# A change to a kernel

A Trainium2 kernel in raw Bass. Each change is traced through the code before it is run; then its result is given, and at the end why.

## The inputs

From the reference program:

~~~python
D_MODEL = 1024
BATCH = 1
SEQ = 512
DEPTH = 1
HEAD_DIM = 64
SWA_Q_HEADS = 8
SWA_KV_HEADS = 2
SWA_GROUP = SWA_Q_HEADS // SWA_KV_HEADS
WINDOW = 128
DIFF_HEADS = 4
DIFF_V_DIM = 2 * HEAD_DIM
SWA_WIDTH = SWA_Q_HEADS * HEAD_DIM
DIFF_WIDTH = DIFF_HEADS * DIFF_V_DIM
MIX_WIDTH = SWA_WIDTH + DIFF_WIDTH
QA_COLS = SWA_Q_HEADS * HEAD_DIM
KA_COLS = SWA_KV_HEADS * HEAD_DIM
VA_COLS = SWA_KV_HEADS * HEAD_DIM
QB_COLS = DIFF_HEADS * 2 * HEAD_DIM
KB_COLS = DIFF_HEADS * 2 * HEAD_DIM
VB_COLS = DIFF_HEADS * DIFF_V_DIM
IN_COLS = QA_COLS + KA_COLS + VA_COLS + QB_COLS + KB_COLS + VB_COLS
IN_SPLITS = (QA_COLS, QA_COLS + KA_COLS, QA_COLS + KA_COLS + VA_COLS,
             QA_COLS + KA_COLS + VA_COLS + QB_COLS,
             QA_COLS + KA_COLS + VA_COLS + QB_COLS + KB_COLS)
Q_BLOCK = 128
D_FF = 4 * D_MODEL
CONV_WIDTH = 3
EPS = 1e-6
N_HEADS = 16
ATTN_WIDTH = N_HEADS * HEAD_DIM
KV_LATENT = 128
IDX_HEADS = 8
IDX_DIM = 64
TOPK_MAX = 256
RNN_WIDTH = 1024
def setup_inputs(seed=0):
    out = dict(first_inputs(seed))
    for name, value in second_inputs(seed + 1).items():
        if name != "x":
            out[name + "_2"] = value
    return out
def setup_inputs(seed=0):
    import zlib
    import numpy as np
    out = dict(_drawn_inputs(seed))
    spreads = {}
    factors = {'diff_lq1': 8.0,
     'conv_b': 2.714,
     'norm_gain_2': 6.655,
     'b_merge_2': 37.799,
     'kv_norm_gain_2': 8.0,
     'idx_ln_gain_2': 8.0,
     'idx_ln_bias_2': 8.0,
     'conv_b_2': 24.26,
     'b_rg_a_2': 64.0,
     'b_rg_x_2': 64.0,
     'final_norm_gain_2': 31.111}
    for name, (base, spread) in spreads.items():
        noise = np.random.default_rng([zlib.crc32(name.encode()), seed]).standard_normal(out[name].shape)
        drawn = base * np.exp(spread * noise) if base else spread * noise
        out[name] = __import__('jax').numpy.asarray(drawn.astype(out[name].dtype))
    for name, factor in factors.items():
        out[name] = (out[name] * factor).astype(out[name].dtype)
    return out
~~~

## The kernel

This version passes the check below. Parts that the changes do not touch are left out, as marked.

~~~python
from contextlib import ExitStack
import concourse.bass as bass
from concourse import mybir
F32 = mybir.dt.float32
F32R = mybir.dt.float32r
I32 = mybir.dt.int32
ALU = mybir.AluOpType
ACT = mybir.ActivationFunctionType
AX_X = mybir.AxisListType.X
P = 128
S = 512
D = 1024
DC = D // P
NB = S // P
# ... lines 15 to 54 left out
def build(nc, panels, xT, cols_in, lamv_in, wi_in, rgw_in, uk_in, uv_in, outT):
    spill = nc.dram_tensor("x2_spill", (P, DC, S), F32, kind="Internal").ap()
    with ExitStack() as ctx:
# ... lines 58 to 73 left out
        PROJ = at("PROJ", [P, 18, S], 96)
# ... lines 75 to 83 left out
        MR = at("MR", [P, S], 194)
        MSQ = at("MSQ", [P, DC, S], 96)
        Y1 = at("Y1", [P, DC, S], 142)
# ... lines 87 to 135 left out
        O512 = at("O512", [P, P], 203)
        O128 = at("O128", [P, P], 203.5)
# ... lines 138 to 142 left out
        PX = ctx.enter_context(nc.psum_tensor("PX", [P, 4, S], F32))
# ... lines 144 to 193 left out
        evac = sem("evac")
        consts = sem("consts")
        act_step = sem("act_step")
        dve_step = sem("dve_step")
        named = {}
        def once(name):
            if name not in named:
                named[name] = sem(name)
            return named[name]
# ... lines 203 to 236 left out
        def _(pool):
# ... lines 238 to 252 left out
            pool.memset(O512[:], 1.0 / 512).then_inc(consts, 1)
            pool.memset(O128[:], 1.0 / 128).then_inc(consts, 1)
# ... lines 255 to 267 left out
        def _(pe):
# ... lines 269 to 351 left out
                        pe.matmul(o, al, wh, start=False, stop=False)
                        mm = pe.matmul(o, ah, wl, start=False, stop=(half == 1 and c == 3))
                    if half == 1 and t < NB - 1:
                        mm.then_inc(once("dn_tile"), 1)
                mm.then_inc(panel_done, 1)
            def turn_back(norm, y, c, tiles):
                for t in tiles:
                    o = BANKS[norm][c][:, t * P:(t + 1) * P]
                    src = y[:, t, c * P:(c + 1) * P]
                    mm = pe.matmul(o, src, DG[:, t, :], start=True, stop=True)
                if NB - 1 in tiles:
                    mm.then_inc(once("tok_turned"), 1)
            def turn_all(norm, y, last_out):
                pe.wait_ge(once("tok_factor"), 4 * TURN[norm] + 2)
                for c in range(4):
                    turn_back(norm, y, c, (0, 1))
                pe.wait_ge(once("tok_factor"), 4 * TURN[norm] + 3)
                for c in range(4):
                    turn_back(norm, y, c, (2,))
                turn_back(norm, y, 4, (0, 1, 2))
                last_out()
                turn_back(norm, y, 5, (0, 1, 2))
                pe.wait_ge(once("tok_factor"), 4 * TURN[norm] + 4)
                for c in range(6):
                    turn_back(norm, y, c, (3,))
            def turn_rest(norm, y, new):
                def chunk_done(c):
                    pe.wait_ge(once(new), c + 1)
                    turn_back(norm, y, 6 + c, range(NB))
                return chunk_done
            pe.wait_ge(consts, 3)
            pe.wait_ge(raw_in[0], 16)
            keep_warm(14)
            gemm_norm("in1", "n1", SQ1, "x1_split")
            def turn_values(t, bank):
                tile = 5 if t == 0 else 13 + t
                for b in range(NB):
                    mm = pe.transpose(PX[:, bank, b * P:(b + 1) * P], PROJ[:, tile, b * P:(b + 1) * P], IDN[:])
                mm.then_inc(once("v_turned"), 1)
            def fill_piece(n):
                k, piece = divmod(n, 8)
                m, quarter = divmod(piece, 4)
                p = FIRST["fill1"][0] + k
                s = p % 2
                if piece == 0:
                    pe.wait_ge(w_lo, p + 1)
                    if k >= 1:
                        pe.wait_ge(evac, p)
                elif piece == 4:
                    pe.wait_ge(once("fill1_out"), k + 1)
                for c in (2 * quarter, 2 * quarter + 1):
                    for w, x in ((WH, XH), (WH, XL), (WL, XH)):
                        mm = pe.matmul(PX[:, 2, :], w[:, s, c, m * P:(m + 1) * P], x[:, c, :],
                                       start=(c == 0 and w is WH and x is XH), stop=(c == DC - 1 and w is WL))
                if piece == 3:
                    mm.then_inc(once("fill1_half"), 1)
                elif piece == 7:
                    mm.then_inc(panel_done, 1)
                elif n in (44, 45):
                    mm.then_inc(once("x1_free"), 1)
            def out_pass(o, p, t, c, c0, xh_first=False):
                s = p % 2
                wh, wl = (w[:, s].rearrange("p a b -> p (a b)")[:, (c - c0) * S:(c - c0 + 1) * S] for w in (WH, WL))
                xh, xl = (x[:, c, t * P:(t + 1) * P] for x in (XH, XL))
                pe.matmul(o, xh, wh, start=(c == c0), stop=False)
                pe.matmul(o, xl, wh, start=False, stop=False)
                return pe.matmul(o, xh, wl, start=False, stop=(c == c0 + 3))
            def low_piece(n):
                t, half = divmod(n, 2)
                p = FIRST["out1"][0] + t // 4
# ... lines 422 to 434 stand in the diff
                p = FIRST["out1"][0] + 2
                if c == 4:
                    pe.wait_ge(w_lo, p + 1)
                    pe.wait_ge(once("att_logits"), 62 if tiles[0] == 0 else 64)
                pe.wait_ge(once("mix_split"), c + 1)
                for t in tiles:
                    mm = out_pass(PG[:, t, :], p, t, c, 4)
                return mm
            def swa_scores(w):
                j, qb = divmod(w, NB)
                if w >= 2:
                    pe.wait_ge(once("att_logits"), 2 * w - 2)
                for m in range(2):
                    rows = slice(m * HD, (m + 1) * HD)
                    keys = slice(max(qb - 1, 0) * P, (qb + 1) * P)
                    mm = pe.matmul(PG[:, 2 * (w % 2) + m, 0:P if qb == 0 else 256], PROJ[rows, j, qb * P:(qb + 1) * P],
                                   PROJ[rows, 4, keys], start=True, stop=True)
                mm.then_inc(once("att_s"), 1)
            def diff_scores(w):
                h, qb = divmod(w - 16, NB)
                if qb == 0:
                    pe.wait_ge(evac, FIRST["fill1"][0] + (1, 3, 5, 6)[h])
                pe.wait_ge(once("att_logits"), 2 * w - 2)
                n = (qb + 1) * P
                for m in range(2):
                    rows = slice(m * HD, (m + 1) * HD)
                    mm = pe.matmul(PG[:, 2 * (w % 2) + m, 0:n], PROJ[rows, 6 + h, qb * P:(qb + 1) * P],
                                   PROJ[rows, 10 + h, 0:n], start=True, stop=True)
                mm.then_inc(once("att_s"), 1)
            def att_turn(w):
                qb = w % NB
                pe.wait_ge(once("att_probs"), w + 1)
                if w >= 1:
                    pe.wait_ge(once("att_copied"), w)
                if w < 16:
                    for m in range(2):
                        for b in range(1 if qb == 0 else 2):
                            to = m * 256 + (P if qb == 0 else b * P)
                            mm = pe.transpose(PX[:, 0, to:to + P], PD[w % 3][:, m, b * P:(b + 1) * P], IDN[:])
                else:
                    for kb in range(qb + 1):
                        mm = pe.transpose(PX[:, 0, kb * P:(kb + 1) * P], PD[w % 3][:, 0, kb * P:(kb + 1) * P], IDN[:])
                mm.then_inc(once("att_turned"), 1)
            def swa_pv(j):
                pe.wait_ge(once("att_copied"), NB * j + NB)
                if j == 0:
                    pe.wait_ge(once("v_copied"), 1)
                else:
                    pe.wait_ge(once("swa_out"), j)
                for kb in range(NB):
                    n = 256 if kb < NB - 1 else P
                    for m in range(2):
                        rows = slice(m * HD, (m + 1) * HD)
                        mm = pe.matmul(PX[rows, 3, kb * P:kb * P + n], VA[:, kb, rows], PTW[:, j % 2, m, kb * 256:kb * 256 + n],
                                       start=(kb == 0), stop=(kb == NB - 1), skip_group_check=True)
                mm.then_inc(once("swa_pv"), 1)
            def mix_sums(k):
                tiles = range(4) if k == 0 else [3 + k]
                if k == 0:
                    pe.wait_ge(consts, 9)
# ... lines 495 to 503 stand in the diff
                pe.wait_ge(once("att_copied"), 16 + NB * h + NB)
                if h == 0:
                    pe.wait_ge(once("swa_out"), 4)
                else:
                    pe.wait_ge(once("diff_out"), h)
                for kb in range(NB):
                    mm = pe.matmul(PX[:, 3, kb * P:], VB[:, h, kb, :], PTD[:, h % 2, kb, kb * P:],
                                   start=(kb == 0), stop=(kb == NB - 1), skip_group_check=True)
                mm.then_inc(once("diff_pv"), 1)
            fill_piece(0)
            fill_piece(1)
            pe.wait_ge(evac, FIRST["in1"][0] + 3)
            swa_scores(0)
            swa_scores(1)
            turn_values(0, 1)
            for w in range(32):
                if w + 2 < 16:
                    swa_scores(w + 2)
                elif w + 2 < 32:
                    diff_scores(w + 2)
                if w < 23:
                    fill_piece(2 * w + 2)
                    fill_piece(2 * w + 3)
                elif w < 31:
                    low_piece(2 * (w - 23))
                    low_piece(2 * (w - 23) + 1)
                else:
                    high_chunk(4, (0, 1))
                att_turn(w)
                if w % NB == 0 and w >= NB:
                    swa_pv(w // NB - 1) if w <= 16 else diff_pv(w // NB - 5)
                if w in (9, 10, 16, 17):
                    t = {9: 1, 10: 2, 16: 3, 17: 4}[w]
                    pe.wait_ge(evac, FIRST["fill1"][0] + (2 if t < 3 else 4))
                    pe.wait_ge(once("v_copied"), t)
                    turn_values(t, 1)
                if w >= 18 and w % NB == 2:
# ... lines 541 to 548 stand in the diff
            pe.wait_ge(w_lo, p + 1)
            for t in range(NB):
                if t == 1:
                    pe.wait_ge(evac, p - 1)
                if t == 3:
                    pe.wait_ge(evac, p)
                o = PX[:, (0, 2, 3)[t], :] if t < 3 else PG[:, 0, :]
                for c in range(4, DC):
                    mm = out_pass(o, p, t, c, 4)
                mm.then_inc(once("y1_tile") if t < 3 else panel_done, 1)
            turn_all("n2", Y4, lambda: pe.wait_ge(evac, FIRST["out1"][0] + 4))
            def unit_turn(pre, src, u, qb, maps):
                pe.wait_ge(once(pre + "_probs"), u + 1)
                if u >= 1:
                    pe.wait_ge(once(pre + "_copied"), u)
                for m in range(maps):
                    for kb in range(qb + 1):
                        mm = pe.transpose(PX[:, m, kb * P:(kb + 1) * P], src[u % 3][:, m, kb * P:(kb + 1) * P], IDN[:])
                mm.then_inc(once(pre + "_turned"), 1)
            gemm_norm("up0", "n3", SQY, "x2_split", chunk_done=turn_rest("n2", Y4, "x2_new"))
            gemm("up1")
            for q, nxt in enumerate(["up2", "up3", None, None]):
                pe.wait_ge(once("a_lo"), 8 * (q + 1))
                for k in range(4):
                    down_panel(q, k)
                if nxt:
                    gemm(nxt)
            turn_all("n4", F4, lambda: pe.wait_ge(evac, FIRST["dn3"][0] + 4))
            def w_idx():
                pe.wait_ge(once("wi_split"), 1)
                for c in range(DC):
                    o = PX[0:8, 0, :]
                    pe.matmul(o, WIH[:, c, :], XH[:, c, :], start=(c == 0), stop=False)
                    pe.matmul(o, WIL[:, c, :], XH[:, c, :], start=False, stop=False)
                    mm = pe.matmul(o, WIH[:, c, :], XL[:, c, :], start=False, stop=(c == DC - 1))
                mm.then_inc(once("wx_ready"), 1)
            def kv_sums():
                pe.wait_ge(evac, FIRST["in2a"][0] + 1)
                pe.matmul(PX[:, 3, :], O128[:], CKV[:, 1, :], start=True, stop=True).then_inc(once("ln_mean"), 1)
                pe.wait_ge(once("kv_sq"), 1)
                pe.matmul(PX[:, 1, :], O128[:], CSQ[:, 0, :], start=True, stop=True).then_inc(once("kv_sum"), 1)
            def ln_sums():
                pe.wait_ge(once("ln_sq"), 1)
                pe.matmul(PX[:, 2, :], O128[:], CSQ[:, 1, :], start=True, stop=True).then_inc(once("ln_sum"), 1)
            def turns():
                pe.wait_ge(once("wxt"), 1)
                pe.wait_ge(once("ln_x"), 1)
                for b in range(NB):
                    mm = pe.transpose(PX[:, 3, b * 8:(b + 1) * 8], WXT[0:8, b * P:(b + 1) * P], IDN[0:8, 0:8])
                mm.then_inc(once("wx_turned"), 1)
            def idx_scores(u):
                qb, j = u // IDX_HEADS + 1, u % IDX_HEADS
                n = (qb + 1) * P
                rows = slice((j % 2) * HD, (j % 2) * HD + HD)
                if u == 0:
                    pe.wait_ge(once("idx_split"), 2)
                if u == 3:
                    pe.wait_ge(once("idx_split"), 3)
                if u >= 4:
                    pe.wait_ge(once("idx_relu"), u - 3)
                qh, ql = (q[rows, j // 2, qb * P:(qb + 1) * P] for q in (QIH, QIL))
                pe.matmul(PX[:, u % 4, 0:n], qh, KIH[rows, 0:n], start=True, stop=False)
                pe.matmul(PX[:, u % 4, 0:n], qh, KIL[rows, 0:n], start=False, stop=False)
                pe.matmul(PX[:, u % 4, 0:n], ql, KIH[rows, 0:n], start=False, stop=True).then_inc(once("idx_s"), 1)
            p0 = FIRST["in2a"][0]
            acc = once("n5_acc")
            one_panel(p0, p0 % 2, ready=(once("x3_split"), 0), chunk_done=turn_rest("n4", F4, "x3_new"))
            one_panel(p0 + 1, (p0 + 1) % 2,
                      quarter_done=lambda: mean_square("n5", [(acc, 1, SQF[:, 0, :]), (acc, 1, SQF[:, 1, :])]))
            kv_sums()
# ... lines 619 to 638 left out
            def filler(u):
# ... lines 640 to 648 left out
                elif piece == 4:
# ... lines 650 to 656 left out
                elif piece == 7:
# ... lines 658 to 729 left out
        def _(act):
# ... lines 731 to 756 left out
            def factor(name, dst, bank=1, count=1):
                if name != "n6":
                    act.preload_act_table_set("natural_log")
                act.wait_ge(once(name + "_sum"), count)
                step_(act.activation(dst, PX[:, bank, :], ACT.Ln, bias=EPST))
                act.wait_ge(act_step, step_.n)
                act.activation(dst, dst, ACT.Exp, scale=-0.5).then_inc(once(name + "_r"), 1)
# ... lines 764 to 783 left out
            def split(name, ready, src, cname=None, dst=XH, tiles=range(DC)):
                for c in tiles:
                    if ready is not None:
                        act.wait_ge(once(ready), c + 1)
                    if cname is None:
                        act.activation(dst[:, c, :], src[:, c, :], ACT.Copy).then_inc(once(name), 1)
                    else:
                        act.activation(dst[:, c, :], src[:, c, :], ACT.Copy, scale=col(cname, c)).then_inc(once(name), 1)
            for k in (1, 3):
                act.dma_start(XT[:, 2 * k:2 * k + 2, :], xT_chunks(k)).then_inc(loaded_x[k], 16)
            hi(0, 0, 0)
            act.wait_ge(loaded_c, 16)
            for k in range(4):
                act.wait_ge(loaded_x[k], 16)
                for c in (2 * k, 2 * k + 1):
                    act.activation(XH[:, c, :], XT[:, c, :], ACT.Copy, scale=col("attn_pre", c)).then_inc(once("x1_hi"), 1)
            hi(1, 1, 0)
            squares("n1", SQ1, XT)
            act.wait_ge(once("lam_dot"), 2)
            act.activation(LDOT, LDOT, ACT.Exp).then_inc(once("lam_exp"), 1)
            act.wait_ge(once("lru_abs"), 1)
            act.activation(SP[:, 8:16], SP[:, 0:8], ACT.Exp, scale=-1.0).then_inc(once("lru_exp"), 1)
            act.wait_ge(once("eps_set"), 1)
            factor("n1", R[:])
            for p in range(3):
                hi_ahead(p)
            def copy_values(t, bank):
                act.wait_ge(once("v_turned"), t + 1)
                dst = VA[:].rearrange("p a b -> p (a b)") if t == 0 else VB[:, t - 1].rearrange("p a b -> p (a b)")
                act.activation(dst, PX[:, bank, :], ACT.Copy).then_inc(once("v_copied"), 1)
            def att_exp(w):
                qb, s = w % NB, w % 3
                n = (qb + 1) * P if w >= 16 else P + 1 if qb == 0 else 257
                act.wait_ge(once("att_logits"), 2 * w + 2)
                for m in range(2):
                    ins = act.activation(PD[s][:, m, 0:n], PD[s][:, m, 0:n], ACT.Exp, bias=NM3[:, 2 * s + m:2 * s + m + 1],
                                         scale=-1.0, accum_out=DEN3[:, 2 * s + m:2 * s + m + 1])
                ins.then_inc(once("att_exp"), 1)
            def att_copy(w):
                qb = w % NB
                b = w // NB % 2
                if qb == 0 and w >= 2 * NB:
                    act.wait_ge(once("swa_pv") if w < 24 else once("diff_pv"), w // NB - 1 if w < 24 else w // NB - 5)
                act.wait_ge(once("att_turned"), w + 1)
                turned = PX[:, 0, :].rearrange("p (a b) -> p a b", b=256)
                if w < 16 and qb == 0:
                    ins = act.activation(PTW[:, b, :, 0:P], turned[:, :, P:256], ACT.Copy)
                elif w < 16:
                    ins = act.activation(PTW[:, b, :, qb * 256 - P:qb * 256 + P], turned, ACT.Copy)
                else:
                    ins = act.activation(PTD[:, b, 0:qb + 1, qb * P:(qb + 1) * P],
                                         PX[:, 0, 0:(qb + 1) * P].rearrange("p (a b) -> p a b", b=P), ACT.Copy)
                ins.then_inc(once("att_copied"), 1)
            def unit_copy(pre, dst, u, qb, maps):
                act.wait_ge(once(pre + "_turned"), u + 1)
                for m in range(maps):
                    ins = act.activation(dst(m, qb), PX[:, m, 0:(qb + 1) * P].rearrange("p (a b) -> p a b", b=P), ACT.Copy)
                ins.then_inc(once(pre + "_copied"), 1)
            def mix_square(k):
                act.wait_ge(once("diff_out") if k else once("swa_out"), k if k else 4)
                for c in range(4) if k == 0 else [3 + k]:
                    act.activation(MSQ[:, c, :], MIX[:, c, :], ACT.Square).then_inc(once("mix_sq"), 1)
            def mix_hi(k, tiles=None):
                for c in tiles or [3 + k]:
                    act.wait_ge(once("mix_y"), c + 1)
                    act.activation(XH[:, c, :], MIX[:, c, :], ACT.Copy).then_inc(once("mix_hi"), 1)
            copy_values(0, 1)
            att_exp(0)
            for w in range(32):
                if w + 1 < 32:
# ... lines 854 to 860 stand in the diff
                if w == 27:
                    hi_ahead(FIRST["out1"][0])
                if w == 31:
# ... lines 864 to 878 stand in the diff
            act.preload_act_table_set("sqrt_and_others")
            for t in range(NB):
                if t % 2 == 0:
                    act.wait_ge(*((once("y1_out"), 1) if t == 0 else (evac, FIRST["out1"][0] + 3)))
                half_squares("n2", Y4, t, 0, SQY)
            token_factors("n2", Y4, (evac, FIRST["out1"][0] + 4), SQY, FIRST["out1"][0] + 3)
            split("x2_hi", "x2_new", XT, "ffn_pre")
            squares("n3", SQY, XT)
            factor("n3", R[:])
            def up(q):
                p0 = FIRST[f"up{q}"][0]
                def conv0(c, k, b, p):
                    act.wait_ge(evac, p + 1)
                    for m in range(2):
                        ins = act.activation(C[:, b, m, :], U[:, b, m, :], ACT.Identity,
                                             bias=col("cb", k + 32 * m), scale=col("cw2", k + 32 * m))
                    ins.then_inc(once("conv0"), 1)
                def a_hi(c, n, b):
                    act.wait_ge(once("a_ready"), n)
                    act.activation(AH[:, q % 2, c, :] if isinstance(c, int) else
                                   AH[:, q % 2, bass.ds(c, 1), :].rearrange("p a n -> p (a n)"),
                                   Z[:, b, :], ACT.Copy).then_inc(once("a_hi"), 1)
                def tanh(n, b):
                    act.wait_ge(once("inner"), n)
                    act.activation(Z[:, b, :], Z[:, b, :], ACT.Tanh, scale=0.7978845608028654).then_inc(once("tanh"), 1)
                def panel(i, b, first):
                    p = i * 2 + (p0 + b)
                    c = i * 2 + b
                    n = c + 8 * q
                    act.wait_ge(panel_done, p + 1)
                    hi(None, (p0 + b) % 2, i + (p0 + b + 2) // 2)
                    conv0(c, n, b, p)
                    if not first:
                        a_hi(c - 1, n, 1 - b)
                    tanh(n + 1, b)
                panel(0, 0, True)
                panel(0, 1, False)
                with act.Fori(1, 4) as i:
                    panel(i, 0, False)
                    panel(i, 1, False)
                a_hi(7, 8 * q + 8, 1)
            up(0)
            up(1)
            hi_stage("dn0")
            up(2)
            hi_stage("dn1")
            up(3)
            hi_stage("dn2")
            p0 = FIRST["dn3"][0]
            act.preload_act_table_set("sqrt_and_others")
            for k in range(2):
                hi_ahead(p0 + k)
            for t in range(NB):
                if t % 2 == 0:
                    act.wait_ge(*((once("f_out"), 1) if t == 0 else (evac, p0 + 2)))
                half_squares("n4", F4, t, 0, SQF)
            hi_ahead(p0 + 2)
            token_factors("n4", F4, (evac, p0 + 4), SQF, p0 + 3)
            split("x3_hi", "x3_new", XT, "norm2")
            act.dma_start(WIR[:], wi_in).then_inc(loaded_wi, 16)
            squares("n5", SQF, XT)
            act.dma_start(spill, XT[:]).then_inc(spilled, 16)
            p0 = FIRST["in2a"][0]
            hi_ahead(p0)
            factor("n5", R[:])
            act.wait_ge(loaded_wi, 16)
            act.activation(WIH[:], WIR[:], ACT.Copy).then_inc(once("wi_hi"), 1)
            act.wait_ge(evac, p0 + 1)
            act.activation(CSQ[:, 0, :], CKV[:, 0, :], ACT.Square).then_inc(once("kv_sq"), 1)
            hi_ahead(p0 + 1)
            act.wait_ge(once("ln_x"), 1)
# ... lines 950 to 1087 left out
            for t in range(4):
                hi_ahead(p0 + t)
                split("m_hi", "m_ready", M2, tiles=(2 * t, 2 * t + 1))
# ... lines 1091 to 1093 left out
            factor("n6", R[:])
        @block.vector
        def _(dve):
# ... lines 1097 to 1107 left out
            def split(name, hi_name, src, cname=None, dh=XH, dl=XL, tiles=range(DC)):
                for c in tiles:
# ... lines 1110 to 1184 left out
            for d in (13, 11, 9, 7, 5, 3, 1):
                link(dve.tensor_tensor(SP[:, 16:24], SP[:, 16:24], SP[:, 8:16], ALU.mult))
                link(dve.tensor_scalar(SP[:, 16:24], SP[:, 16:24], 1.0 / d, None, ALU.add))
            link(dve.tensor_tensor(SP[:, 16:24], SP[:, 16:24], SP[:, 0:8], ALU.mult))
            link(dve.tensor_scalar(SP[:, 8:16], lru, -1.0, 0.0, ALU.mult, ALU.max))
            link(dve.scalar_tensor_tensor(out=SP[:, 0:8], in0=SP[:, 16:24], scalar=2.0, in1=SP[:, 8:16],
                                          op0=ALU.mult, op1=ALU.add))
            step_(dve.tensor_scalar(NEG_SP4, SP[:, 0:8], -4.0, None, ALU.mult))
            step_(dve.tensor_scalar(HALF_B, COL[:, COLS["b_rg_a"]:COLS["b_rg_a"] + 16], 0.5, None, ALU.mult))
            step_(dve.tensor_scalar(HALF_M, COL[:, COLS["b_merge"]:COLS["b_merge"] + 16], 0.5, None, ALU.mult))
            link(dve.tensor_scalar(POS_SP4, SP[:, 0:8], 4.0, None, ALU.mult))
            dve.wait_ge(once("n1_r"), 1)
            dve.wait_ge(once("q_scales"), 8)
            for k in range(3):
                dve.wait_ge(panel_done, k + 1)
                if k < 2:
                    for t in range(2):
                        ins = dve.scalar_tensor_tensor(out=PROJ[:, 2 * k + t, :], in0=PG[:, 2 * (k % 2) + t, :],
                                                       scalar=QSC[:, 2 * k + t:2 * k + t + 1], in1=R[:],
                                                       op0=ALU.mult, op1=ALU.mult)
                else:
                    ins = dve.tensor_tensor(two(PROJ, k), psum_of(k), rr(), ALU.mult)
                ins.then_inc(evac, 1)
            def att_logits(w):
                qb, s = w % NB, w % 3
                dve.wait_ge(once("att_s"), w + 1)
                if w >= 3:
                    dve.wait_ge(once("att_turned"), w - 2)
                n = (qb + 1) * P if w >= 16 else P if qb == 0 else 256
                if w < 16:
                    j = w // NB
                    dve.tensor_copy(PD[s][:, :, n:n + 1], NSK[:, 2 * j:2 * j + 2].rearrange("p (a b) -> p a b", b=1))
                for m in range(2):
                    if w < 16:
                        dist, first, slope = NDS[:, 256 - n:], NSK[:, 2 * j + m:2 * j + m + 1], SLOPES_1[PAIR_HEADS[j][m]]
                    else:
                        dist, first, slope = NECF[:, (3 - qb) * P:], 3e38, SLOPES_1[8 + w // NB - 4]
                    dve.tensor_tensor_reduce(out=PD[s][:, m, 0:n], in0=dist, in1=PG[:, 2 * (w % 2) + m, 0:n],
                                             scale=-slope, scalar=first, op0=ALU.add, op1=ALU.min,
                                             accum_out=NM3[:, 2 * s + m:2 * s + m + 1]).then_inc(once("att_logits"), 1)
            def att_probs(w):
                qb, s = w % NB, w % 3
                den = DEN3[:, 2 * s:2 * s + 2]
                dve.wait_ge(once("att_exp"), w + 1)
                link(dve.reciprocal(den, den))
                if w < 16:
                    n = P if qb == 0 else 256
                    for m in range(2):
                        ins = dve.tensor_scalar(PD[s][:, m, 0:n], PD[s][:, m, 0:n], den[:, m:m + 1], None, ALU.mult)
                else:
                    n = (qb + 1) * P
                    link(dve.tensor_scalar(RTL, den[:, 1:2], LAM, None, ALU.mult))
                    link(dve.tensor_scalar(PD[s][:, 1, 0:n], PD[s][:, 1, 0:n], RTL, None, ALU.mult))
                    ins = dve.scalar_tensor_tensor(out=PD[s][:, 0, 0:n], in0=PD[s][:, 0, 0:n], scalar=den[:, 0:1],
                                                   in1=PD[s][:, 1, 0:n], op0=ALU.mult, op1=ALU.subtract)
                ins.then_inc(once("att_probs"), 1)
            def fill1_out(k, m):
                tile = FILL_TILES[k][m]
                if m == 0:
                    dve.wait_ge(once("fill1_half"), k + 1)
                else:
                    dve.wait_ge(panel_done, FIRST["fill1"][0] + k + 1)
                if 6 <= tile < 10:
                    ins = dve.scalar_tensor_tensor(out=PROJ[:, tile, :], in0=PX[:, 2, :], scalar=SCALE / SLOPES_1[2 + tile],
                                                   in1=R[:], op0=ALU.mult, op1=ALU.mult)
                else:
                    ins = dve.tensor_tensor(PROJ[:, tile, :], PX[:, 2, :], R[:], ALU.mult)
                ins.then_inc(evac if m else once("fill1_out"), 1)
            def low_out(t):
                if t % 4 == 3:
# ... lines 1255 to 1261 stand in the diff
                dve.tensor_copy(MIX[:, j, :], PX[:, 3, :]).then_inc(once("swa_out"), 1)
            def mix_scale(k, tiles=None):
                dve.wait_ge(once("mix_r"), k + 1)
                for c in tiles or [3 + k]:
                    dve.scalar_tensor_tensor(out=MIX[:, c, :], in0=MIX[:, c, :],
                                             scalar=col("swa_out", c) if k == 0 else SUBLN,
                                             in1=MR[:], op0=ALU.mult, op1=ALU.mult).then_inc(once("mix_y"), 1)
            def mix_lo(k, tiles=None):
                for c in tiles or [3 + k]:
                    dve.wait_ge(once("mix_hi"), c + 1)
                    dve.tensor_tensor(XL[:, c, :], MIX[:, c, :], XH[:, c, :].bitcast(F32), ALU.subtract)\
                        .then_inc(once("mix_split"), 1)
            def diff_out(h):
                dve.wait_ge(once("diff_pv"), h + 1)
                dve.tensor_copy(MIX[:, 4 + h, :], PX[:, 3, :]).then_inc(once("diff_out"), 1)
            dve.wait_ge(once("distances"), 2)
            att_logits(0)
            att_logits(1)
            att_probs(0)
            for w in range(32):
                if w % 2 == 1 and w <= 23:
# ... lines 1283 to 1304 stand in the diff
            def first_half(norm):
                dve.wait_ge(once("tok_sum"), 8 * TURN[norm] + NB)
                dve.tensor_scalar(MSV, SSA, 1.0 / 1024, EPS, ALU.mult, ALU.add).then_inc(once("tok_half"), 1)
            def token_factor(norm, t):
                r = [RTK[:, 3 * t + k:3 * t + k + 1] for k in range(3)]
                if t == 0:
                    dve.wait_ge(once("tok_half"), TURN[norm] + 1)
                dve.wait_ge(once("tok_sum"), 8 * TURN[norm] + NB + t + 1)
                step_(dve.scalar_tensor_tensor(out=r[2], in0=SSB[:, t:t + 1], scalar=1.0 / 1024, in1=MSV[:, t:t + 1],
                                               op0=ALU.mult, op1=ALU.add))
                dve.wait_ge(once("tok_root"), 4 * TURN[norm] + t + 1)
                link(dve.reciprocal(r[0], MSR[:, t:t + 1]))
                link(dve.scalar_tensor_tensor(out=r[1], in0=r[0], scalar=r[2], in1=r[0], op0=ALU.mult, op1=ALU.mult))
                link(dve.tensor_scalar(r[1], r[1], -0.5, 1.5, ALU.mult, ALU.add))
                dve.tensor_scalar(DG[:, t, :], IDN[:], r[0], r[1], ALU.mult, ALU.mult).then_inc(once("tok_factor"), 1)
            p = FIRST["out1"][0] + 2
            dve.wait_ge(panel_done, p + 1)
            for k in range(2):
                dve.tensor_tensor(Y4[:, 2 * k:2 * k + 2, 0:S], PG[:, 2 * k:2 * k + 2, :], two(Y1, k), ALU.add)\
                    .then_inc(evac if k else once("y1_out"), 1)
            lo_ahead(p)
            for t in range(NB):
                if t < 3:
                    dve.wait_ge(once("y1_tile"), t + 1)
                else:
                    dve.wait_ge(panel_done, p + 2)
                dve.tensor_tensor(Y4[:, t, S:], PX[:, (0, 2, 3)[t], :] if t < 3 else PG[:, 0, :], PROJ[:, 14 + t, :], ALU.add)\
                    .then_inc(once("tok_y") if t < 3 else evac, 1)
                if t == 1:
                    first_half("n2")
                if t in (1, 2):
                    token_factor("n2", t - 1)
            token_factor("n2", 2)
            token_factor("n2", 3)
            def post(norm, cname, new, hi_name, lo_name, gain, ahead):
                for c in range(DC + 1):
                    if c < DC:
                        dve.wait_ge(once("tok_turned"), 8 * TURN[norm] + c + 1)
                        dve.scalar_tensor_tensor(out=XT[:, c, :], in0=BANKS[norm][c], scalar=col(cname, c),
                                                 in1=XT[:, c, :], op0=ALU.mult, op1=ALU.add).then_inc(once(new), 1)
                    if c >= 1:
                        k = c - 1
                        dve.wait_ge(once(hi_name), k + 1)
                        dve.scalar_tensor_tensor(out=XL[:, k, :], in0=XT[:, k, :], scalar=col(gain, k),
                                                 in1=XH[:, k, :].bitcast(F32), op0=ALU.mult, op1=ALU.subtract)\
                            .then_inc(once(lo_name), 1)
                lo_ahead(ahead)
            post("n2", "attn_post", "x2_new", "x2_hi", "x2_split", "ffn_pre", FIRST["out1"][0] + 3)
            add_pairs("n3", SQY, 3)
            dve.wait_ge(once("n3_r"), 1)
            def up(q):
                p0 = FIRST[f"up{q}"][0]
                def one(buf, c):
                    return buf[:, q % 2, c, :] if isinstance(c, int) else \
                        buf[:, q % 2, bass.ds(c, 1), :].rearrange("p a n -> p (a n)")
                def a_mult(n, b):
                    dve.wait_ge(once("tanh"), n)
                    link(dve.scalar_tensor_tensor(out=Z[:, b, :], in0=Z[:, b, :], scalar=1.0, in1=C[:, b, 0, :],
                                                  op0=ALU.add, op1=ALU.mult))
                    dve.scalar_tensor_tensor(out=Z[:, b, :], in0=Z[:, b, :], scalar=0.5, in1=C[:, b, 1, :],
                                             op0=ALU.mult, op1=ALU.mult).then_inc(once("a_ready"), 1)
                def a_lo(c, n, b):
                    dve.wait_ge(once("a_hi"), n)
                    dve.tensor_tensor(one(AL, c), Z[:, b, :], one(AH, c).bitcast(F32), ALU.subtract)\
                        .then_inc(once("a_lo"), 1)
                def panel(i, b, first):
                    p = i * 2 + (p0 + b)
                    c = i * 2 + b
                    n = c + 8 * q
                    dve.wait_ge(panel_done, p + 1)
                    dve.tensor_tensor(U[:, b], psum_of(p0 + b), rr(), ALU.mult).then_inc(evac, 1)
# ... lines 1376 to 1679 left out
            for t in range(4):
# ... lines 1681 to 1688 left out
                if t >= 1:
                    split("m_split", "m_hi", M2, tiles=(2 * t - 2, 2 * t - 1))
            split("m_split", "m_hi", M2, tiles=(6, 7))
# ... lines 1692 to 1764 left out
~~~

## The check

Each version is built for the chip and then run in the instruction-level simulator with its race detector on. The run must end, and the outputs must be finite and agree with the reference within bounds. A version can fail by a data race, a semaphore race, a deadlock, NaN or inf, wrong values, a read of memory that it has not written, or a refusal by the build. The simulator fills memory that was never written with NaN and refuses most reads of bytes that still belong to an earlier tile.

## Change 1, to the kernel above

~~~diff
--- before.py
+++ after.py
@@ -422,13 +422,16 @@
                 if half == 0:
                     if t % 4 == 0:
                         pe.wait_ge(w_lo, p + 1)
+                    if t == 1:
                         pe.wait_ge(evac, p)
-                    else:
-                        pe.wait_ge(once("low_out"), t - t // 4)
+                    elif t == 5:
+                        pe.wait_ge(evac, p)
+                    elif t >= 2:
+                        pe.wait_ge(once("low_out"), t - 1 - (t - 2) // 4)
                 for c in (2 * half, 2 * half + 1):
                     if t == 0:
                         pe.wait_ge(once("mix_split"), c + 1)
-                    mm = out_pass(PX[:, 2, :], p, t % 4, c, 0)
+                    mm = out_pass(PX[:, 1 + t % 2, :], p, t % 4, c, 0)
                 if half == 1:
                     mm.then_inc(panel_done if t % 4 == 3 else once("low_tile"), 1)
             def high_chunk(c, tiles):
@@ -495,9 +498,11 @@
                     pe.wait_ge(once("v_copied"), 5)
                 else:
                     pe.wait_ge(once("mix_r"), k)
+                if k == 3:
+                    pe.wait_ge(once("low_out"), 6)
                 for c in tiles:
                     pe.wait_ge(once("mix_sq"), c + 1)
-                    mm = pe.matmul(PX[:, 1, :], O512[:] if k == 0 else O128[:], MSQ[:, c, :], start=(c == tiles[0]),
+                    mm = pe.matmul(PX[:, 3 if k < 3 else 1, :], O512[:] if k == 0 else O128[:], MSQ[:, c, :], start=(c == tiles[0]),
                                    stop=(c == tiles[-1]))
                 mm.then_inc(once("mix_sum"), 1)
             def diff_pv(h):
@@ -541,8 +546,9 @@
                     mix_sums((w - 18) // NB)
             high_chunk(4, (2, 3))
             diff_pv(3)
-            high_chunk(5, range(4))
+            high_chunk(5, (0, 1, 2))
             mix_sums(4)
+            high_chunk(5, (3,))
             high_chunk(6, range(4))
             high_chunk(7, range(4)).then_inc(panel_done, 1)
             p = FIRST["out1"][0] + 3
@@ -854,7 +860,7 @@
                     att_exp(w + 1)
                 if w % NB == 3 and w <= 23:
                     hi_ahead(FIRST["fill1"][0] + w // NB)
-                if w == 22:
+                if w == 21:
                     for n in range(2):
                         act.wait_ge(once("x1_free"), n + 1)
                         mix_hi(0, (2 * n, 2 * n + 1))
@@ -864,15 +870,18 @@
                     hi_ahead(FIRST["out1"][0] + 1)
                 if w >= 17 and w % NB == 1:
                     mix_square((w - 17) // NB)
+                if w == 31:
+                    att_copy(w)
                 if w >= 18 and w % NB == 3:
-                    factor("mix", MR[:], 1, (w - 19) // NB + 1)
+                    factor("mix", MR[:], 3 if w < 31 else 1, (w - 19) // NB + 1)
+                if w < 31:
+                    att_copy(w)
                 if w >= 25 and w % NB == 1:
                     mix_hi((w - 21) // NB)
-                att_copy(w)
                 if w in (9, 10, 16, 17):
                     copy_values({9: 1, 10: 2, 16: 3, 17: 4}[w], 1)
+            mix_square(4)
             mix_hi(3)
-            mix_square(4)
             factor("mix", MR[:], 1, 5)
             mix_hi(4)
             hi_ahead(FIRST["out1"][0] + 2)
@@ -1255,7 +1264,7 @@
                     dve.wait_ge(panel_done, FIRST["out1"][0] + t // 4 + 1)
                 else:
                     dve.wait_ge(once("low_tile"), t + 1 - t // 4)
-                dve.tensor_copy(Y1[:, t, :] if t < 4 else PROJ[:, 10 + t, :], PX[:, 2, :])\
+                dve.tensor_copy(Y1[:, t, :] if t < 4 else PROJ[:, 10 + t, :], PX[:, 1 + t % 2, :])\
                     .then_inc(evac if t % 4 == 3 else once("low_out"), 1)
             def swa_out(j):
                 dve.wait_ge(once("swa_pv"), j + 1)
@@ -1283,22 +1292,24 @@
                     fill1_out(w // 4, 0 if w % 4 == 1 else 1)
                 if w >= 24:
                     low_out(w - 24)
+                if w == 21:
+                    mix_scale(0, (2, 3))
+                if w >= 26 and w % NB == 2:
+                    mix_lo((w - 22) // NB)
                 if w + 2 < 32:
                     att_logits(w + 2)
+                if w == 22:
+                    mix_lo(0, range(4))
                 if w + 1 < 32:
                     att_probs(w + 1)
                 if w % NB == 1 and w >= 5:
                     swa_out(w // NB - 1) if w <= 17 else diff_out(w // NB - 5)
-                if w in (20, 21):
-                    mix_scale(0, (2 * w - 40, 2 * w - 39))
+                if w == 20:
+                    mix_scale(0, (0, 1))
                 if w >= 24 and w % NB == 0:
                     mix_scale((w - 20) // NB)
-                if w == 22:
-                    mix_lo(0, range(4))
-                if w >= 25 and w % NB == 1:
-                    mix_lo((w - 21) // NB)
+            diff_out(3)
             mix_scale(3)
-            diff_out(3)
             mix_lo(3)
             mix_scale(4)
             mix_lo(4)
~~~

### Trace

1. Hunks in order.
 - PE `low_piece`: moves PX bank 2 to `1 + t % 2`; new waits on `evac` and `low_out`.
 - PE `mix_sums`: bank 1 becomes 3 for k<3 and stays 1 for k=3,4; k=3 waits `low_out` 6.
 - PE tail: `mix_sums(4)` goes between tiles 0-2 and tile 3 of `high_chunk(5)`.
 - ACT: `mix_hi(0)` moves from w=22 to 21; later `mix_hi` goes behind `att_copy`; `att_copy(31)` goes before the factor; the factor bank is 3, then 1; `mix_square(4)` goes before `mix_hi(3)`.
 - DVE `low_out`: reads bank `1 + t % 2`.
 - DVE loop: `mix_scale(0)`, `mix_lo(0..2)` and `diff_out(3)` move.

2. Low tiles run at PE w=23..30 with t=w-23. Even t uses bank 1, odd t bank 2. `low_out` counts t=0,1,2,4,5,6 as 1..6; t=3 and 7 raise `evac`. Writer waits:
 - t=1: `evac` ≥ FIRST[out1], so `fill1_out(5,1)` (DVE w=23) has left bank 2.
 - t=2: 2-1-0=1, the read of t=0. t=3: 2, the read of t=1. t=4: 4-1-0=3, the read of t=2.
 - t=5: `evac` ≥ FIRST[out1]+1, the read of t=3.
 - t=6: 6-1-1=4, the read of t=4. t=7: 5, the read of t=5.
 Each count names exactly the last reader of that bank. The reader's `low_tile` and `panel_done` targets are unchanged and still match.

3. Is bank 1 free at t=0, now that its `evac` wait is gone? Its last writer was `turn_values(4, 1)` at w=17, read by `copy_values(4)`. `mix_sums(0)` at PE w=18 waits `v_copied` 5, and the other mix sums before w=30 no longer use bank 1. Weights are still covered by `w_lo`, and the operands by `mix_split`.

4. Bank 3 is now shared by PV results and mix sums. `mix_sums(0)` at w=18 needs `mix_sq` 1, made after ACT waited `swa_out` 4, so `swa_out(3)` has read the bank. Then `diff_pv(0)` at w=20 waits only `swa_out` 4 and `att_copied` 20. Can it overwrite the sum before Ln reads it? ACT at w=19 runs `factor`, whose Exp waits for Ln through `act_step`, and only then `att_copy(19)`, the 20th `att_copied`. So the Ln has finished.

5. The same at later trips. `mix_sums(1)` at w=22 needs `mix_sq` 5, from ACT w=21 after `diff_out` 1. Its Ln is at ACT w=23, before `att_copy(23)`; `diff_pv(1)` needs `att_copied` 24. `mix_sums(2)` at w=26 needs `mix_sq` 6 after `diff_out` 2; its Ln at w=27 precedes `att_copy(27)`, and `diff_pv(2)` needs 28. Both directions are ordered in each trip.

6. `att_copy(31)` now precedes its factor, which would break that argument for bank 3. But k=3 uses bank 1. `mix_sums(3)` at PE w=30 follows t=7 (bank 2); the last bank 1 reader is t=6, and `low_out` 6 is exactly that. `mix_sums(4)` reuses bank 1 after `mix_r` 4, past the Ln. `diff_pv(3)` waits `diff_out` 3 for bank 3. The Trainium skill (PSUM page) makes any two engines on one bank and quadrant an error; no such pair is left unordered here.

7. `mix_hi(0)` at ACT w=21: does XH get overwritten while fill1 reads it? It waits `x1_free` 1 and 2, from n=44 and 45 (k=5, m=1, chunks 0-1 and 2-3), issued at PE w=21. n=46,47 read only chunks 4-7. XL[0..3] is written after `mix_hi`, so after the same reads. For chunk 4, `mix_hi(1)` follows `att_copy(25)`, hence `att_turned` 26, long after n=47.

8. Does w=21 deadlock? Piece 44 waits `fill1_out` 6, DVE's first item at w=21, which needs `fill1_half` 6 from n=43 (PE w=20). DVE enters w=21 after `mix_scale(0,(0,1))`, needing `mix_r` 1 from ACT w=19. It then does `mix_scale(0,(2,3))`, giving `mix_y` 4. `att_logits(23)` needs `att_s` 24, issued before piece 44. `att_probs(22)` needs `att_exp(22)`, which ACT issues before `mix_hi(0)`. `diff_out(0)` needs `diff_pv(0)` from PE w=20, and ACT's `mix_square(1)` then goes on. No cycle.

9. DVE w=22: `att_logits(24)` needs `att_s` 25 from PE w=22, whose `evac` target 5 panels into fill1 was met at w=19; `mix_lo(0)` needs `mix_hi` 4 from ACT w=21. PE w=23 then finds `mix_split` 4. `mix_lo(1)` at DVE w=26 needs `mix_hi` 5 from ACT w=25, behind `att_copy(25)`, which needs PE w=25 only; that needs `low_out` 1 and `att_probs` 26, both DVE w=24. `mix_lo(2)` at w=30 needs ACT w=29 in the same way. PE w=31 needs `mix_split` 5, already given.

10. PE w=30 stalls on `low_out` 6, the first item of DVE w=30. DVE gets there after `att_probs(30)` and `diff_out(2)` (`diff_pv` 3, PE w=28). `low_tile` 6 comes from PE w=29. No cycle.

11. MR reuse: the factor at w=23 overwrites MR after `mix_hi(0)` waited `mix_y` 4; w=27 after `mix_y` 5; w=31 after `mix_y` 6; the fifth factor after `mix_hi(3)` waited `mix_y` 7. All DVE readers of MR are finished each time.

12. Tail. PE: `diff_pv(3)` needs `att_copied` 32 (ACT w=31) and `diff_out` 3. DVE `diff_out(3)` follows `low_out(7)`, giving 4; ACT `mix_square(4)` gives `mix_sq` 8. ACT w=31's factor needs `mix_sum` 4 (PE w=30), so `mix_r` 4 frees `mix_scale(3)`. PE's `high_chunk(5,(0,1,2))` needs `mix_split` 6 from DVE w=30, `mix_sums(4)` needs `mix_r` 4 and `mix_sq` 8, and chunks 6 and 7 need 7 and 8. MSQ chunk 7 covers PROJ tile 7, whose scores ended at w=23. `high_chunk(5,(3,))` adds no special wait, since only c=4 has one, already passed.

13. Later banks: y1 t=1 uses bank 2 after `evac` FIRST[out1]+2, which `low_out(7)` gives. Bank 3 at t=2 is free because `mix_sq` 8 follows `diff_out` 4. The bodies of `hi_ahead` and the low-weight producer are left out; their calls keep their places.

14. No fault was found. The riskiest access is `diff_pv(0..2)` overwriting the mix sum in bank 3 without a wait on `mix_r`. It is closed by `pe.wait_ge(once("att_copied"), 16 + NB * h + NB)` together with `att_copy(w)` standing after `factor` for w<31. The forecast is a pass.

Verdict before the run: it passes the check (chance of passing: 91 in 100).

### Result

The version passed the check. It also gave the right result on a Trainium2 chip.

## Why change 1 passed

A near version failed with a data race:

~~~text
PsumBankConflict: PSUM bank conflict (core 0): PE WRITE(PX) and the earlier Activation READ(PX) both use PSUM bank 7, partitions 0-31, and nothing orders them: the earlier instruction is Activation instruction #152 and engine PE is only synchronized with Activation instructions through #151.
Prior Instruction I-5751 : ACT Activation wait:S[mix_sum]>=4 out=[dt.float32@MR_67_set:[[512, 128], [1, 512]]] in=[dt.float32@PX_set+1536:[[2048, 128], [1, 512]], dt.float32@SM_129_set+88:[[240, 128], [1, 1]], 1, 0] func=ActivationFunctionType.Ln  update:S[act_step]++1
[cut]
~~~

From that version to this one:

~~~diff
--- before.py
+++ after.py
@@ -499,7 +499,9 @@
                 else:
                     pe.wait_ge(once("mix_r"), k)
+                if k == 3:
+                    pe.wait_ge(once("low_out"), 6)
                 for c in tiles:
                     pe.wait_ge(once("mix_sq"), c + 1)
-                    mm = pe.matmul(PX[:, 3, :], O512[:] if k == 0 else O128[:], MSQ[:, c, :], start=(c == tiles[0]),
+                    mm = pe.matmul(PX[:, 3 if k < 3 else 1, :], O512[:] if k == 0 else O128[:], MSQ[:, c, :], start=(c == tiles[0]),
                                    stop=(c == tiles[-1]))
                 mm.then_inc(once("mix_sum"), 1)
@@ -872,5 +874,5 @@
                     att_copy(w)
                 if w >= 18 and w % NB == 3:
-                    factor("mix", MR[:], 3, (w - 19) // NB + 1)
+                    factor("mix", MR[:], 3 if w < 31 else 1, (w - 19) // NB + 1)
                 if w < 31:
                     att_copy(w)
@@ -881,5 +883,5 @@
             mix_square(4)
             mix_hi(3)
-            factor("mix", MR[:], 3, 5)
+            factor("mix", MR[:], 1, 5)
             mix_hi(4)
             hi_ahead(FIRST["out1"][0] + 2)
~~~

The weak place is PX bank 3, now shared by PV results and the mix sums. `diff_pv` never waits for `mix_r`; it waits `pe.wait_ge(once("att_copied"), 16 + NB * h + NB)`: 20, 24, 28, 32. For the first three, ACT w=19, 23 and 27 runs `factor` before `att_copy(w)`, and the factor's `Exp` waits for its `Ln` through `act_step`, so the count implies that the bank has been read.

At w=31 the order is reversed: `att_copy(31)` comes first, so 32 says nothing about that `Ln`. The near version still kept this sum in bank 3. Its message names an `Ln` with `mix_sum>=4` reading `PX_set+1536`, which is PX bank 3 (PSUM bank 7), as Activation #152, with PE synchronized only through #151. The PE write is not named; likely it is `diff_pv(3)` and #151 is `att_copy(31)`.

This version uses `3 if k < 3 else 1` on PE and `3 if w < 31 else 1` on ACT, so that pair no longer shares a bank. Bank 1 is free because `low_out` 6 is the read of t=6. The rule, from the PSUM skill page and the message, is that two engines' accesses to one bank and quadrant must be ordered.

The trace in hindsight. The forecast was right. Steps 4 to 6 decided it: they tie `diff_pv` at 20, 24 and 28 to `factor` before `att_copy`. Step 6 then says that `att_copy(31)` "would break that argument for bank 3", which is what the near version's message shows. Recounted, the `low_out` targets 1, 2, 3, 4, 5, 6, the `evac` targets, pieces 43 to 47, and `mix_y` 4, 5, 6, 7 agree with the code. Step 9 is incomplete where it says that `att_copy(25)` needs PE w=25 only: ACT first passes `mix_square(2)`, which waits `diff_out` 2 from DVE w=25, still ahead of `mix_lo(1)` at DVE w=26, so its conclusion holds. Step 13 leaves the bodies of `hi_ahead` and the low-weight producer open. The passing simulator run settles those doubts for the checker, and the chip run gave the right result too.

To carry over. When a PSUM bank gains a second user that is protected only by another semaphore's count, check for every trip, the last included, that the reading instruction finishes before that increment. If one trip reorders the two, give it another bank or its own wait.
